# A change to a kernel

A Trainium2 kernel in raw Bass. Each change is traced through the code before it is run; then its result is given, and at the end why.

## The inputs

From the reference program:

~~~python
D_MODEL = 1024
BATCH = 1
SEQ = 512
DEPTH = 1
HEAD_DIM = 128
HEADS_PER_GROUP = 4
DILATION_GROUPS = ((128, 1), (512, 4), (2048, 16))
N_GROUPS = 3
ATT_WIDTH = HEADS_PER_GROUP * HEAD_DIM
QKV_WIDTH = N_GROUPS * ATT_WIDTH
BAND_BLOCK = 128
LRU_WIDTH = D_MODEL
LRU_BLOCKS = 16
LRU_BLOCK_DIM = LRU_WIDTH // LRU_BLOCKS
CONV_WIDTH = 4
LRU_C = 8.0
N_BRANCHES = 2
NORM_EPS = 1e-6
NEG_INF = -1e30
SPLIT_SIZES = (QKV_WIDTH, QKV_WIDTH, QKV_WIDTH, ATT_WIDTH, LRU_WIDTH, LRU_WIDTH, N_BRANCHES * D_MODEL)
IN_WIDTH = 3 * QKV_WIDTH + ATT_WIDTH + 2 * LRU_WIDTH + N_BRANCHES * D_MODEL
DEPTH_2 = 2
GRID_W = 64
CTX_LEN = 256
D_MIX = D_MODEL
N_MIXERS = 4
GROUP_W = D_MIX // N_MIXERS
N_PARTS = 10
D_IN = N_PARTS * GROUP_W
CONV_A_K = 31
DIFF_HEADS = 4
DIFF_DQK = GROUP_W // (2 * DIFF_HEADS)
DIFF_DV = 2 * DIFF_DQK
ROPE_HALF = DIFF_DQK // 2
ROPE_BASE = 10000.0
Q_BLOCK = 128
CHUNK = 128
SG_GROUPS = 4
SG_DIM = GROUP_W // SG_GROUPS
CONV_D_K = 3
D_FF = 4 * D_MODEL
def setup_inputs(seed=0):
    out = dict(first_inputs(seed))
    for name, value in second_inputs(seed + 1).items():
        if name != "x":
            out[name + "_2"] = value
    return out
def setup_inputs(seed=0):
    import zlib
    import numpy as np
    out = dict(_drawn_inputs(seed))
    spreads = {}
    factors = {'b_mod': 3.873,
     'g_pre': 3.011,
     'conv_b': 6.335,
     'b_rg': 60.387,
     'b_ig': 48.782,
     'g_post': 3.747,
     'conv_a_b_2': 8.0,
     'ln_a_g_2': 7.551,
     'ln_a_b_2': 64.0,
     'lam_q1_2': 4.619,
     'lam_k1_2': 6.512,
     'lam_q2_2': 8.0,
     'lam_k2_2': 8.0,
     'subln_g_2': 7.421,
     'sg_ln_g_2': 8.0,
     'sg_ln_b_2': 64.0,
     'sg_b_2': 7.877,
     'norm2_g_2': 4.059}
    for name, (base, spread) in spreads.items():
        noise = np.random.default_rng([zlib.crc32(name.encode()), seed]).standard_normal(out[name].shape)
        drawn = base * np.exp(spread * noise) if base else spread * noise
        out[name] = __import__('jax').numpy.asarray(drawn.astype(out[name].dtype))
    for name, factor in factors.items():
        out[name] = (out[name] * factor).astype(out[name].dtype)
    return out
~~~

## The kernel

This version passes the check below. Parts that the changes do not touch are left out, as marked.

~~~python
import math
from contextlib import ExitStack
import numpy as np
import concourse.bass as bass
from concourse import mybir
F32 = mybir.dt.float32
F32R = mybir.dt.float32r
ACT = mybir.ActivationFunctionType
ALU = mybir.AluOpType
AX_X = mybir.AxisListType.X
P = 128
D = 1024
KT = D // P
T = 512
TC = 256
DH = 128
EPS = 1e-6
TX = T + TC
NEG = -1e30
CW = 256
WF = KT * CW
L2 = 2
GW = 256
TAPS_A = 31
FF = 4096
NFB = FF // D
XPA = TX + 60
XPD = TX + 4
CONV_STEPS = 2 * TAPS_A
QSCALE = 32 ** -0.5
W_IN_ORDER = (0, 1, 2, 3, 4, 6, 5, 8, 9, 7)
Y_ORDER = (4, 5, 6, 7, 0, 1, 2, 3)
# ... lines 33 to 40 left out
QK_AT, V_AT, G_AT = (0, 7, 14, 17), (3, 10), (6, 13)
C_L = C_WO + N_WO
N_WIN, N_WOUT, N_FF = 10, 4, 8 * NFB
# ... lines 44 to 96 left out
class Plan:
    def __init__(self, l):
        self.per = 5 if l == 0 else 4
        self.units = 4 * self.per
        self.cut = 3 * self.per
# ... lines 102 to 104 left out
    def start(self, v):
        return self.a + 3 * v if v < self.cut else self.b + 3 * (v - self.cut)
    def scores(self, v):
        return self.start(v) - 3
    def turned(self, v):
        return self.start(v) + 2
# ... lines 111 to 116 stand in the diff
    def __init__(self, nc, base):
        self.nc, self.base = nc, ceil32(base)
    def at(self, name, shape, kb, dt=F32):
        n = 4
        for s in shape[1:]:
            n *= s
        assert self.base + int(kb * 1024) + n <= self.nc.sbuf_usable_end, name
        return self.nc.alloc_sbuf_tensor_at(name, list(shape), dt, offset=self.base + int(kb * 1024))
class Chain:
    def __init__(self, eng, sem):
        self.eng, self.sem, self.n = eng, sem, 0
    def link(self, ins):
        ins.then_inc(self.sem, 1)
        self.n += 1
        self.eng.wait_ge(self.sem, self.n)
# ... lines 132 to 136 left out
class Side:
    def __init__(self, sem, name, w, st, bc, sd, rs, nt):
        self.w, self.nj = w, w // P
# ... lines 140 to 143 left out
        self.scaled, self.high, self.shifted, self.low = (
            sem(f"{name}_{x}") for x in ("scaled", "high", "shifted", "low"))
def tile(ap, i):
    return ap[:, bass.ds(i, 1), :].rearrange("p o t -> p (o t)")
def build(nc, wst, mst, cbt, vec, xrs, xin, cin, gst, cst, msk, rop, row, sgw, sgb, out):
    with ExitStack() as ctx:
        m = Map(nc, nc.sbuf_base)
        def sem(name):
            return ctx.enter_context(nc.semaphore(name))
# ... lines 153 to 162 left out
        cT = m.at("cT", [P, KT, TC], 76)
# ... lines 164 to 188 left out
        coef = [scol(16), scol(16)]
# ... lines 190 to 194 left out
        sv_sum, sv_mean, sv_sq, sv_sd, sv_rs = (scol(6) for _ in range(5))
        assert cols[0] <= 512
        banks = ctx.enter_context(nc.psum_tensor("banks", [P, 8, 512], F32))
        acc = banks[:, 0:4, :].rearrange("p (c b) t -> p c (b t)", c=2)
        aux = banks[:, 4:8, :]
        flat = banks[:].rearrange("p a b -> p (a b)")
        ctx_acc = banks[:, 1, :].rearrange("p (c t) -> p c t", c=2)
# ... lines 202 to 236 left out
        ntc = m.at("ntc", [P, 3, TC], 204.84375)
        nsq1 = m.at("nsq1", [P, KT, TC], 152)
        hch = m.at("hch", [P, KT, TC], 128, F32R)
        hcl = m.at("hcl", [P, KT, TC], 136, F32R)
        rope = m.at("rope", [P, 2, T], 90.5)
# ... lines 242 to 247 stand in the diff
        yca = m.at("yca", [P, 2, TX], 144)
        aconv = m.at("aconv", [P, 2, XPA - 30], 150.5)
# ... lines 250 to 252 left out
        svn = m.at("svn", [P, 6, GW], 156.75)
        ug = m.at("ug", [P, 2, TX], 162.75)
        cx = m.at("cx", [P, 2, XPD], 168.75)
        sqm = m.at("sqm", [P, 2, TX], 174.8125)
# ... lines 257 to 268 left out
        stack = [m.at(f"stack{b}", [P, 4, TX], 60 + 12 * b, F32R) for b in range(2)]
# ... lines 270 to 274 left out
        relu = m.at("relu", [P, 2, TX], 192)
# ... lines 276 to 287 left out
        acc_ready = [sem(f"acc_ready{c}") for c in range(2)]
        acc_free = [sem(f"acc_free{c}") for c in range(2)]
# ... lines 290 to 295 left out
        x_kept, x_again = sem("x_kept"), sem("x_again")
        stacked = [sem(f"stacked{b}") for b in range(2)]
        x_back = [sem(f"x_back{b}") for b in range(2)]
        SX = Side(sem, "x_norm", T, aux[:, 3, 0:4], aux[:, 1, 0:T], sdx, rsx, ntx)
        SC = Side(sem, "c_norm", TC, aux[:, 0, 0:2], aux[:, 2, 0:TC], sdq, rsq, ntc)
# ... lines 301 to 304 left out
        lru_ps, lru_ri, lru_ta, lru_z, lru_sq, lru_out, lru_hi, lru_lo = (
            sem(f"lru_{x}") for x in ("ps", "ri", "ta", "z", "sq", "out", "hi", "lo"))
# ... lines 307 to 311 left out
        mix_done, mxh_done, mxl_done = sem("mix_done"), sem("mxh_done"), sem("mxl_done")
        x_done, post_scaled = sem("x_done"), sem("post_scaled")
# ... lines 314 to 320 stand in the diff
            sem(f"ln_{x}") for x in ("mean", "cen", "sq", "st", "sd", "rs", "bc", "t", "fin", "gelu"))
        sv_cen, sv_squared, sv_root = (sem(f"sv_{x}") for x in ("cen", "squared", "root"))
# ... lines 323 to 333 stand in the diff
        n_mix, n_ff, c_mix, c_ff = [], [], [], []
        for l in range(L2):
            n_mix.append(Norm(SX, True))
# ... lines 337 to 412 left out
        def layer(pe, l, gemm, norm_sums, norm_spread, wait_low, weights, step):
# ... lines 414 to 416 left out
            nj = 6 if l == 0 else 4
            p = PLAN[l]
            u0 = p.u0
            def rotated(b, n):
                for c in range(2):
                    pe.wait_ge(acc_free[c], n + 1)
                for c in range(2):
                    last = pe.matmul(aux[:, 2 * b + c, :], perm, qk[b][:, c, 0:T], start=True, stop=True)
                last.then_inc(rot, 1)
            def by_token(n, s, blocks, place, at):
                wh, wl = (w.rearrange("p (k f) -> p k f", k=KT) for w in (whi[s][:], wlo[n % W_RING][:]))
                for i, b in enumerate(blocks):
                    hi, lo, o = (hxh, hxl, P * b) if b < 4 else (hch, hcl, P * (b - 4))
                    for k in range(KT):
                        at(KT * i + k)
                        pe.matmul(place(b), hi[:, k, o:o + P], wh[:, k, :], start=(k == 0), stop=False)
                        pe.matmul(place(b), lo[:, k, o:o + P], wh[:, k, :], start=False, stop=False)
                        last = pe.matmul(place(b), hi[:, k, o:o + P], wl[:, k, :], start=False, stop=(k == KT - 1))
                return last
            def scores(v):
# ... lines 437 to 443 stand in the diff
                    pe.wait_ge(q_e, u0 + v)
                if v == p.cut:
# ... lines 446 to 497 left out
            def variances():
                pe.wait_ge(m_sq, l + 1)
# ... lines 500 to 521 left out
            def fill(g):
                for v in range(p.units):
                    if g == p.scores(v):
                        scores(v)
                    if g == p.values(v):
                        values(v)
                    if g == p.turned(v):
                        turn(v)
                if g == p.mean:
                    means()
                if g == p.sums:
                    variances()
                if g == p.spread:
                    spread()
                if g == p.mix:
                    s_mixed()
# ... lines 538 to 548 stand in the diff
                elif j == 4:
                    weights(base + 4)
                    for c in range(2):
# ... lines 552 to 558 stand in the diff
                n = base + j
# ... lines 560 to 579 stand in the diff
                fill(g)
            def o_turned(c):
                pe.wait_ge(o_n, 2 * l + c + 1)
                pe.wait_ge(q_on, u0 + p.units)
# ... lines 584 to 587 left out
            gemm(base, 0, own, ready=lambda k: pe.wait_ge(y_lo, KT * l + Y_ORDER.index(k) + 1),
                 between={(0, 0): lambda: o_turned(0), (0, 2): lambda: o_turned(1)}, order=Y_ORDER)
# ... lines 590 to 593 left out
            if l == 0:
# ... lines 595 to 600 left out
                for c in range(2):
# ... lines 602 to 607 left out
                    last.then_inc(acc_ready[c], 1)
                n += 1
                weights(n)
                for k in range(KT):
                    if k == 4:
                        norm_sums(SX, n_ff[0], nsq2)
                    wait_low(SC, c_ff[0], k)
# ... lines 615 to 634 left out
            for b in range(0, NFB):
                for kind in range(2):
                    for i in range(4):
# ... lines 638 to 640 left out
                        if l == 0 and n == base + N_FF - 1:
# ... lines 642 to 647 left out
                            for c in range(2):
# ... lines 649 to 652 left out
                                last.then_inc(acc_ready[c], 1)
                            norm_spread(SX, n_mix[1])
                            continue
                        ready = None
                        if (kind, i) == (1, 0):
                            ready = lambda k: pe.wait_ge(f_lo, KT * b + (KT * NFB * l + k + 1))
                        gemm(n, i % 2, hid if kind else own, ready=ready)
        def layer_act(act, l, split, norm_square, norm_root, norm_high, mod_shift):
            base = C_L + l * N_L
            two = l == 0
            wx = TX if two else T
            nj = wx // P
            p = PLAN[l]
            u0 = p.u0
            act.wait_ge(lam_s, l + 1)
            act.activation(lam_x, lam_p, ACT.Exp).then_inc(lam_e, 1)
            def high(b):
                w = TX if two or b else T
                act.wait_ge(roped, 4 * l + 2 * b + 2)
                act.activation(qk_h[b][:, :, 0:w], qk[b][:, :, 0:w], ACT.Copy).then_inc(qk_hi, 1)
            for j, (dst, func) in enumerate(((av, ACT.Copy), (sigt, ACT.Sigmoid), (qk[0], ACT.Copy),
                                             (qk[1], ACT.Copy),
# ... lines 675 to 683 stand in the diff
                        act.activation(dst[:, c, 0:T], acc[:, c, 0:T], func)
                        ins = act.activation(dst[:, c, T:TX], acc[:, c, T:TX], func, scale=QSCALE)
                    elif j == 1 and two:
                        act.activation(dst[:, c, 0:T], acc[:, c, 0:T], func)
                        ins = act.activation(dst[:, c, T:TX], acc[:, c, TX:TX + TC], func)
# ... lines 689 to 715 stand in the diff
                    if j == 6:
                        act.wait_ge(qk_kept[1], 32 * (l + 1))
# ... lines 718 to 728 stand in the diff
            def upto(g):
                while done[0] + 8 < g and done[0] < 80:
# ... lines 731 to 750 left out
            def scaled(v):
# ... lines 752 to 758 left out
            def out(v):
# ... lines 760 to 764 left out
                act.activation(ptd[:, v % 2, 0:w], turned[:, 0:w], ACT.Copy).then_inc(q_pt, 1)
            def square_o(c):
                act.wait_ge(q_on, u0 + p.units * (c + 1) // 2)
                act.activation(osq[:, 0:nj, :], onat[:, 0:nj, c * P:(c + 1) * P], ACT.Square).then_inc(o_sq, 1)
# ... lines 769 to 773 left out
            def run(v0, v1):
                for part in range(2):
                    exp(v0, part)
                for v in range(v0, v1):
                    if v + 1 < v1:
                        exp(v + 1, 0)
                    if v > v0:
                        scaled(v - 1)
                    if v + 1 < v1:
                        exp(v + 1, 1)
                    if p.turned(v) < 80:
                        out(v)
            run(0, p.cut)
            scaled(p.cut - 1)
            act.wait_ge(acc_free[1], base + 7)
            for j in range(nj):
# ... lines 790 to 803 stand in the diff
            act.wait_ge(m_st, l + 1)
            act.activation(lnd[:, 0:nj], ps_st[:, 0:nj], ACT.Sqrt, bias=epsc, scale=1.0 / GW).then_inc(m_sd, 1)
# ... lines 806 to 816 left out
            def y_high(i):
# ... lines 818 to 822 left out
                elif k in (6, 7):
                    act.wait_ge(acc_free[1], base + N_WIN)
# ... lines 825 to 835 left out
            act.wait_ge(acc_ready[1], base + N_WIN)
# ... lines 837 to 886 left out
            def ff(b, end=False):
                for i in range(2):
                    for s in range(2):
                        n = 8 * b + (base + 2 * i + s)
                        for c in range(2):
                            t = 4 * i + 2 * s + c
                            f0 = KT * b + (KT * NFB * l + t)
                            act.wait_ge(acc_ready[c], n + 1)
                            act.wait_ge(f_sq, f0 + 1)
                            act.activation(relu[:, c, 0:wx], acc[:, c, 0:wx], ACT.Relu).then_inc(acc_free[c], 1)
# ... lines 897 to 900 left out
                            ins.then_inc(f_hi, 1)
                        split(n + 2)
                for i in range(4):
                    if end and i < 3:
# ... lines 905 to 910 stand in the diff
                ff(b, end=(b == NFB - 1))
            n = base + N_FF - 1
            if l == 0:
                for c in range(2):
                    act.wait_ge(x_free, c + 1)
                    if c:
# ... lines 917 to 925 stand in the diff
                    act.wait_ge(acc_free[c], n + 1)
                    norm_square(SX, xT, nsqf, KT - 2 + c)
                norm_root(SX, n_fin)
        def layer_dve(dve, link, l, split, norm_inverse, norm_scale, modulate, modulation, coefficients):
            base = C_L + l * N_L
            two = l == 0
            wx = TX if two else T
            nj = wx // P
# ... lines 934 to 938 left out
            dve.tensor_reduce(lam_p, scr.rearrange("p (i d) -> p i d", i=2), AX_X, ALU.add).then_inc(lam_s, 1)
            dve.wait_ge(lam_e, l + 1)
# ... lines 941 to 947 left out
            def rotate(b):
                src, scale = qk[b], (QSCALE, 1.0)[b]
                dve.wait_ge(ld_rope[l], 16)
                dve.wait_ge(rot, 2 * l + b + 1)
                for c in range(2):
# ... lines 953 to 957 left out
                    dve.tensor_tensor(src[:, c, 0:T], src[:, c, 0:T], tmp[:, 0:T], ALU.add).then_inc(roped, 1)
            def low(b):
                w = TX if two or b else T
                dve.wait_ge(qk_hi, 2 * l + b + 1)
                dve.tensor_tensor(qk_l[b][:, :, 0:w], qk[b][:, :, 0:w], qk_h[b][:, :, 0:w].bitcast(F32), ALU.subtract
                                  ).then_inc(qk_lo, 1)
            taps = [0]
            def conv(count):
                for _ in range(min(count, CONV_STEPS - taps[0])):
                    tap, c = taps[0] // 2, taps[0] % 2
                    w = vcol(f"caw{l}", c * TAPS_A + tap, 1)
                    if tap == 0:
                        ins = dve.tensor_scalar(aconv[:, c, 0:wc], gpad[:, c, 0:wc], w, vcol(f"cab{l}", c, 1),
                                                ALU.mult, ALU.add)
                    else:
                        dve.wait_ge(conv_step, CONV_STEPS * l + taps[0] - 1)
                        ins = dve.scalar_tensor_tensor(aconv[:, c, 0:wc], gpad[:, c, tap:tap + wc], w,
                                                       aconv[:, c, 0:wc], ALU.mult, ALU.add)
                    ins.then_inc(conv_step, 1)
                    taps[0] += 1
# ... lines 978 to 983 stand in the diff
                        for o, d, w in ((0, 15, T), (T, T + 45, TC))[:2 if two else 1]:
# ... lines 985 to 1005 stand in the diff
                    ins = dve.memset(cx[:, :, o:o + w], 0.0)
                ins.then_inc(cx_zero, 1)
            def evict(j, c):
                n = base + j
                if j == 5 and c:
                    cx_pads()
# ... lines 1012 to 1021 stand in the diff
                    ins = dve.tensor_tensor(dconv[:, c, 0:T], acc[:, c, 0:T], dconv[:, c, 0:T], ALU.mult)
                    if two and c:
                        ins = dve.tensor_tensor(dconv[:, :, T + 2:T + 2 + TC], ctx_acc, dconv[:, :, T + 2:T + 2 + TC],
# ... lines 1025 to 1031 stand in the diff
                for tap in range(3):
                    for c in range(2):
                        w = vcol(f"cdw{l}", 3 * c + tap, 1)
# ... lines 1035 to 1075 left out
            def sub_norm(c):
# ... lines 1077 to 1079 left out
                for h in range(2):
                    d = c * P + 64 * h
                    o3 = onat[:, 0:nj, d:d + 64]
                    link(dve.tensor_tensor(o3, o3, ors[:, o + h:o + 2 * nj:2].rearrange("p (g o) -> p g o", o=1)
                                           .to_broadcast([P, nj, 64]), ALU.mult))
                    ins = dve.scalar_tensor_tensor(o3, o3, 1.0 - lam_init,
# ... lines 1086 to 1107 stand in the diff
                for o, so, w in ((0, 0, T), (T, T + 30, TC))[:2 if two else 1]:
                    ins = dve.tensor_tensor(yca[:, c, o:o + w], aconv[:, c, so:so + w], score[:, o:o + w], ALU.subtract)
            ins.then_inc(m_cen, 1)
# ... lines 1111 to 1121 stand in the diff
            dve.wait_ge(m_bc, l + 1)
# ... lines 1123 to 1128 stand in the diff
                if i:
                    dve.wait_ge(s_out, 2 * l + 1)
                dve.wait_ge(sg_bias, 2 * l + 2)
                dve.scalar_tensor_tensor(tmp[:, 0:wx].rearrange("p (j q) -> p j q", q=P),
                                         ps[:, 0:wx].rearrange("p (j q) -> p j q", q=P), vcol(f"sgg{l}", c, 1),
                                         bsg[:, c:c + 1, :].to_broadcast([P, nj, P]), ALU.mult, ALU.add
# ... lines 1135 to 1143 stand in the diff
                src = {4: ug, 6: dconv, 0: yca}.get(k - c)
                x = src[:, c, 0:T] if src is not None else y_att[c][:, 0:T]
                o = T + 2 if src is dconv else T
                xc = src[:, c, o:o + TC] if src is not None else y_att[c][:, T:TX]
# ... lines 1148 to 1160 left out
            def residual(t, c, part, segs, done):
                for z in segs:
                    dst, o, w = ((xT, 0, T), (cT, T, TC))[z]
# ... lines 1164 to 1172 left out
            for j in range(N_WOUT - 1):
                n = base + j
                for c in range(2):
                    dve.wait_ge(acc_ready[c], n + 1)
# ... lines 1177 to 1179 left out
            def last_x(c):
                dve.wait_ge(acc_ready[c], n + 1)
# ... lines 1182 to 1199 left out
            def ff(b, end=False):
                for i in range(2):
                    for s in range(2):
                        n = 8 * b + (base + 2 * i + s)
                        for c in range(2):
# ... lines 1205 to 1207 left out
                            dve.tensor_tensor(fsq[:, c, 0:wx], relu[:, c, 0:wx], relu[:, c, 0:wx], ALU.mult
                                              ).then_inc(f_sq, 1)
                            dve.wait_ge(f_sq, f0 + 3)
                            dve.wait_ge(f_hi, f0 + 1)
# ... lines 1212 to 1215 left out
                            ins.then_inc(f_lo, 1)
                        split(n + 2)
                        ff_modulation(b, 2 * i + s)
                for i in range(4):
                    n = 8 * b + (base + 4 + i)
                    if end and two and i == 3:
# ... lines 1222 to 1225 left out
                        for c in range(2):
                            dve.wait_ge(acc_ready[c], n + 1)
                            residual(KT - 2 + c, c, 1, (1,), acc_free[c])
                        for c in range(2):
# ... lines 1230 to 1235 stand in the diff
                        dve.wait_ge(acc_ready[c], n + 1)
                        residual(2 * i + c, c, 1, both, acc_free[c])
                    if not (end and (not two and i > 1)):
# ... lines 1239 to 1246 left out
        def _(sync):
# ... lines 1248 to 1251 left out
            def load_w(n):
                sync.wait_ge(acc_ready[1], n - W_RING + 1)
# ... lines 1254 to 1270 left out
            sync.wait_ge(acc_ready[1], N_FIRST)
# ... lines 1272 to 1277 left out
            def keep_x(l):
                if l:
                    sync.wait_ge(x_free, 2)
                else:
                    sync.wait_ge(x_done, KT)
# ... lines 1283 to 1304 stand in the diff
                                       qk_dram[l][2 * b + part, h // 2, rows_, 0:w].rearrange("(i d) t -> d i t", i=2)
                                       ).then_inc(stacked[h % 2], 16)
            def bring_back(l, part):
                p = PLAN[l]
                sync.wait_ge(q_s, p.u0 + p.per * (3 + part))
                k = slice(6, KT) if part else slice(0, 6)
                sync.dma_start(xT[:, k, :], x_dram[l][:, k, :]).then_inc(x_back[part], 16)
                if part and l == 0:
                    sync.dma_start(cT[:], cin).then_inc(x_back[1], 16)
            for n in range(N_CHUNKS):
# ... lines 1315 to 1318 left out
                if n == C_PB:
                    sync.wait_ge(acc_ready[1], C_PB)
# ... lines 1321 to 1327 left out
                    load_w(n + W_RING)
                if l >= 0 and j == 2:
# ... lines 1330 to 1336 stand in the diff
                    bring_back(l, j // 9)
            for k in range(KT):
# ... lines 1339 to 1342 left out
        def _(pool):
            def add_square(d, q, sq, k):
                pool.wait_ge(d.squared, KT * q.i + k + 1)
                if k > 1:
                    pool.wait_ge(d.added, q.a + k - 1)
                pool.tensor_tensor(sq[:, 0, :], sq[:, 0, :], sq[:, k, :], ALU.add).then_inc(d.added, 1)
            def context_low(q, turns=range(KT)):
                for k in turns:
                    pool.wait_ge(SC.shifted, KT * q.m + k + 1)
                    pool.tensor_tensor(hcl[:, k, :], ntc[:, k % 3, :], hch[:, k, :].bitcast(F32), ALU.subtract
                                       ).then_inc(SC.low, 1)
            def add_squares(d, q, sq):
                for k in range(1, KT - 1):
                    add_square(d, q, sq, k)
# ... lines 1357 to 1359 left out
            pool.wait_ge(acc_ready[1], C_PB)
            pool.dma_start(cT[:], cin).then_inc(ld_ctx, 16)
# ... lines 1362 to 1365 left out
            context_low(c_mix[0], range(4))
            add_square(SX, n_post, nsq, 5)
            context_low(c_mix[0], range(4, KT))
            add_square(SX, n_post, nsq, 6)
# ... lines 1370 to 1377 stand in the diff
                pool.dma_start(bsg[:], sgb[l]).then_inc(ld_sg, 16)
                for k in range(1, KT - 1):
                    if l == 0:
                        add_square(SC, c_ff[0], nsqc, k)
# ... lines 1382 to 1386 left out
        def _(pe):
            def gemm(n, s, rhs, first=False, ready=None, between={}, order=tuple(range(KT)), at=None, fill=None):
                weights(n)
                steps = [(k, c) for k in order for c in range(2)] if ready else \
                    [(k, c) for c in range(2) for k in order]
                for k, c in steps:
                    if (c, k) in between:
                        between[c, k]()
                    if fill:
                        fill(n, KT * c + k)
                    if k == order[0] and not first:
                        pe.wait_ge(acc_free[c], n if at is None else n - 3 if n < 6 else n - 1)
                    if ready and c == 0:
                        ready(k)
                    last = step(n, s, k, c, rhs, order, at and (lambda r: at(n, c)))
                    if k == order[-1]:
                        last.then_inc(acc_ready[c], 1)
            def norm_sums(d, q, sq, slot=KT - 1):
                pe.wait_ge(d.added, q.a + KT - 2)
                for j in range(d.nj):
                    pe.matmul(d.st[:, j:j + 1], sq[:, 0, j * P:(j + 1) * P], ones[:, 0:1], start=(j == 0), stop=False,
                              skip_group_check=True)
                pe.wait_ge(d.squared, KT * (q.i + 1))
                for j in range(d.nj):
                    last = pe.matmul(d.st[:, j:j + 1], sq[:, slot, j * P:(j + 1) * P], ones[:, 0:1], start=False,
                                     stop=True, skip_group_check=True)
                last.then_inc(d.summed, 1)
            def norm_spread(d, q):
                pe.wait_ge(d.inverted, q.i + 1)
                for j in range(d.nj):
                    last = pe.matmul(d.bc[:, j * P:(j + 1) * P], d.rs[:, j:j + 1].to_broadcast([P, P]), ident,
                                     start=True, stop=True)
                last.then_inc(d.spread, 1)
            def wait_low(d, q, k):
                pe.wait_ge(d.low, KT * q.m + k + 1)
# ... lines 1422 to 1435 left out
            def fill(n, i):
                attend(pe, 16 * (n - FILLED) + i)
# ... lines 1438 to 1528 left out
        def _(act):
# ... lines 1530 to 1532 left out
            def split(n):
                if n < 5:
                    act.wait_ge(w_next[n - N_FIRST], 16)
                else:
                    act.wait_ge(w_loaded[n % W_RING], 16 * ((n - 5) // W_RING) + 16)
                if n > N_FIRST:
                    act.wait_ge(acc_ready[1], n - 1 if n > 5 else n - 3)
                act.activation(whi[n % 2 if n > N_FIRST else n][:], raw[w_place(n)][:], ACT.Copy).then_inc(w_hi, 1)
            def norm_square(d, src, sq, k):
                act.activation(sq[:, k, :], src[:, k, :], ACT.Square).then_inc(d.squared, 1)
            def norm_root(d, q):
                act.wait_ge(d.summed, q.i + 1)
                act.activation(d.sd, d.st, ACT.Sqrt, bias=epsc, scale=1.0 / D).then_inc(d.rooted, 1)
            def norm_high(d, q, hi, k, shift):
                act.wait_ge(d.scaled, KT * q.m + k + 1)
                act.activation(hi[:, k, :], d.nt[:, k % 3, :], ACT.Identity, bias=shift).then_inc(d.high, 1)
                if d is SC:
                    act.wait_ge(d.high, KT * q.m + k + 1)
                    act.activation(d.nt[:, k % 3, :], d.nt[:, k % 3, :], ACT.Identity, bias=shift).then_inc(d.shifted, 1)
            def mod_shift(part, k, z):
                o = mod2_0 + 2 * (3 * KT * part + k) + z
                return small[:, o:o + 1]
# ... lines 1555 to 1584 left out
            def evict(n, c):
                act.wait_ge(acc_ready[c], n + 1)
                if n in G_AT:
                    dst = att[:, 2 * G_AT.index(n) + c, :]
                elif n in range(V_AT[0], G_AT[0]) or n in range(V_AT[1], G_AT[1]):
                    p = n // V_AT[1]
                    dst = vb[p][:, n - V_AT[p], 2 * c:2 * c + 2, :].rearrange("p a d -> p (a d)")
                else:
                    h = sum(n >= i for i in QK_AT) - 1
                    dst = qkb[h % 2][:, 2 * (n - QK_AT[h]) + c, :]
# ... lines 1595 to 1689 left out
        def _(dve):
            chain = Chain(dve, dve_step)
            link = chain.link
            def split(n):
                r = w_place(n)
                dve.wait_ge(w_hi, n + 1 - N_FIRST)
                dve.tensor_tensor(wlo[r][:], raw[r][:], whi[n % 2 if n > N_FIRST else n][:].bitcast(F32), ALU.subtract
                                  ).then_inc(w_lo, 1)
# ... lines 1698 to 1714 left out
            def norm_inverse(d, q):
                dve.wait_ge(d.rooted, q.i + 1)
                dve.reciprocal(d.rs, d.sd).then_inc(d.inverted, 1)
            def norm_scale(d, q, src, k, scale):
                if k == 0:
                    dve.wait_ge(d.spread, q.i + 1)
                if k >= 3:
                    dve.wait_ge(d.low, KT * q.m + k - 2)
                dve.scalar_tensor_tensor(d.nt[:, k % 3, :], src[:, k, :], scale, d.bc, ALU.mult, ALU.mult
                                         ).then_inc(d.scaled, 1)
# ... lines 1725 to 1728 left out
            def mod_shift(part, k, z):
                o = mod2_0 + 2 * (3 * KT * part + k) + z
                return small[:, o:o + 1]
# ... lines 1732 to 1914 left out
def layout(inp):
# ... lines 1916 to 1932 left out
    for l in range(L2):
        parts = _columns(inp["w_in_2"][l], CW)
# ... lines 1935 to 2015 left out
~~~

## The check

Each version is built for the chip and then run in the instruction-level simulator with its race detector on. The run must end, and the outputs must be finite and agree with the reference within bounds. A version can fail by a data race, a semaphore race, a deadlock, NaN or inf, wrong values, a read of memory that it has not written, or a refusal by the build. The simulator fills memory that was never written with NaN and refuses most reads of bytes that still belong to an earlier tile.

## Change 1, to the kernel above

~~~diff
--- before.py
+++ after.py
@@ -111,6 +111,9 @@
     def values(self, v):
         return self.start(v) + 4
 PLAN = [Plan(_l) for _l in range(L2)]
+STACKED = ((0, 1, 0, 1), (0, 1, 1, 0))
+def stacks_in(l, h):
+    return (24 * l + (16, 0, 24)[h]) if h in (0, 2) else 8 * (2 * l + h // 2 + 1)
 def ceil32(n):
     return (n + 31) // 32 * 32
 class Map:
@@ -242,6 +245,7 @@
         rows = m.at("rows", [P, 192], 95.25)
         nsq2 = m.at("nsq2", [P, KT, T], 144)
         nsqc = m.at("nsqc", [P, KT, TC], 160)
+        nsqm = m.at("nsqm", [P, KT, TC], 136)
         nsq3 = m.at("nsq3", [P, KT - 1, T], 192)
         nsqf = m.at("nsqf", [P, KT, T], 176)
         gpad = m.at("gpad", [P, 2, XPA], 144)
@@ -314,7 +318,7 @@
         ld_ctx, ld_vec = sem("ld_ctx"), sem("ld_vec")
         ld_sg = sem("ld_sg")
         ld_rope, ld_rows = ([sem(f"ld_{x}{l}") for l in range(L2)] for x in ("rope", "rows"))
-        lam_s, lam_e, lam_ok = sem("lam_s"), sem("lam_e"), sem("lam_ok")
+        lam_s, lam_e = sem("lam_s"), sem("lam_e")
         glu, cx_zero, conv_step = sem("glu"), sem("cx_zero"), sem("conv_step")
         rot, roped = sem("rot"), sem("roped")
         m_mean, m_cen, m_sq, m_st, m_sd, m_rs, m_bc, m_t, m_fin, gelus = (
@@ -323,11 +327,12 @@
         s_nat, s_mix, s_out, sg_bias = (sem(x) for x in ("sg_nat", "sg_mix", "sg_out", "sg_bias"))
         pads, d_step, d_taps = sem("pads"), sem("d_step"), sem("d_taps")
         y_hi, y_lo = sem("y_hi"), sem("y_lo")
+        ctx_out = sem("ctx_out")
         q_s, q_m, q_e, q_w, q_t, q_pt, q_o, q_on = (
             sem(f"diff_{x}") for x in ("s", "m", "e", "w", "t", "pt", "o", "on"))
         o_sq, o_var, o_sd, o_n, o_t = (sem(f"sub_{x}") for x in ("sq", "var", "sd", "n", "t"))
         sg_added = sem("sg_added")
-        f_relu, f_hi, f_sq, f_lo = (sem(f"ff_{x}") for x in ("relu", "hi", "sq", "lo"))
+        f_hi, f_sq, f_lo = (sem(f"ff_{x}") for x in ("hi", "sq", "lo"))
         qk_hi, qk_lo = sem("qk_hi"), sem("qk_lo")
         stored = sem("stored")
         n_pre, n_post = Norm(SX, True), Norm(SX, False)
@@ -437,7 +442,7 @@
                 h, j = v // p.per, v % p.per
                 st = stack[h % 2]
                 if j == 0:
-                    pe.wait_ge(stacked[h % 2], 16 * 8 * (2 * l + h // 2 + 1))
+                    pe.wait_ge(stacked[h % 2], 16 * stacks_in(l, h))
                 if v == 0:
                     pe.wait_ge(roped, 4 * l + 4)
                 else:
@@ -538,11 +543,10 @@
             for j in range(5):
                 rhs = XC if j in (3, 4) or l == 0 and j > 1 else X
                 if j == 0:
-                    gemm(base, 0, rhs, first=(l == 0), ready=lambda k: wait_low(SX, n_mix[l], k))
+                    gemm(base, 0, rhs, first=(l == 0), ready=lambda k: wait_low(SX, n_mix[l], k),
+                         between={(0, 5): lambda: norm_sums(SC, c_mix[1], nsqm)} if l else {})
                 elif j == 1 and l:
-                    gemm(base + 1, 1, rhs, between={(1, 4): lambda: norm_sums(SC, c_mix[1], nsqc)})
-                elif j == 2 and l:
-                    gemm(base + 2, 0, rhs, between={(0, 4): lambda: norm_spread(SC, c_mix[1])})
+                    gemm(base + 1, 1, rhs, between={(0, 1): lambda: norm_spread(SC, c_mix[1])})
                 elif j == 3:
                     wait_low(SC, c_mix[l], KT - 1)
                     gemm(base + 3, 1, rhs, between={(0, 3): lambda: rotated(0, base + 2)})
@@ -552,7 +556,7 @@
                         pe.wait_ge(acc_free[c], base + 4)
                         by_token(base + 4, 0, (3 * c, 3 * c + 1, 3 * c + 2),
                                  lambda b: acc[:, c, CW * (b - 3 * c):CW * (b - 3 * c) + CW],
-                                 lambda i: rotated(1, base + 3) if (c, i) == (0, 9) else None).then_inc(acc_ready[c], 1)
+                                 lambda i: rotated(1, base + 3) if (c, i) == (0, 3) else None).then_inc(acc_ready[c], 1)
                 else:
                     gemm(base + j, j % 2, rhs)
             for j in range(5, N_WIN):
@@ -560,20 +564,24 @@
                 weights(n)
                 if j == 5:
                     per = 3 if l == 0 else 2
-                    pe.wait_ge(acc_free[1], n)
+                    def at(i):
+                        if (c, i) == (0, 2 * per):
+                            pe.wait_ge(acc_free[1], n)
+                        if i % per == 0:
+                            fill(8 * c + i // per)
                     for c in range(2):
                         pe.wait_ge(acc_free[c], n)
                         by_token(n, 1, (2 * c, 2 * c + 1, 4 + c)[:per],
                                  lambda b: acc[:, c, CW * (b % 2):CW * (b % 2) + CW] if b < 4 else ctx_acc[:, b - 4, :],
-                                 lambda i: fill(8 * c + i // per) if i % per == 0 else None).then_inc(acc_ready[c], 1)
+                                 at).then_inc(acc_ready[c], 1)
                     continue
                 for c in range(2):
                     for k in range(KT):
                         fill(16 * (j - 5) + 8 * c + k)
                         if k == 0:
                             pe.wait_ge(acc_free[c], n)
-                        if k == 0 and c == 0:
-                            pe.wait_ge(acc_free[1], n)
+                        if k == 0 and c == 0 and l == 0:
+                            pe.wait_ge(ctx_out, j - 5)
                         last = step(n, j % 2, k, c, own, at=lambda r: ctx_acc[:, c, :] if r[2] else acc[:, c, 0:T])
                     last.then_inc(acc_ready[c], 1)
             for g in range(80, 90):
@@ -675,9 +683,8 @@
                                              (vnat[:].rearrange("p (c i) f -> p c (i f)", c=2), ACT.Copy))):
                 n = base + j
                 wj = TX if two or j in (3, 4) else T
-                if j == 2 and l:
-                    for k in range(4):
-                        norm_high(SC, c_mix[1], hch, k, mod_shift(0, k, 1))
+                if j > 2:
+                    high(j - 3)
                 for c in range(2):
                     act.wait_ge(acc_ready[c], n + 1)
                     if j == 2 and two:
@@ -689,27 +696,23 @@
                     else:
                         ins = act.activation(dst[:, c, 0:wj], acc[:, c, 0:wj], func)
                     ins.then_inc(acc_free[c], 1)
-                    if j == 2 and l and c == 0:
+                    if j == 1 and l and c == 0:
                         for k in range(4, KT):
                             norm_high(SC, c_mix[1], hch, k, mod_shift(0, k, 1))
-                    if j > 2 and c == 0:
-                        high(j - 3)
                 if j == 0 and l:
-                    for k in range(KT):
-                        act.wait_ge(acc_free[k % 2], base - 4 + k // 2 + 1)
-                        norm_square(SC, cT, nsqc, k)
-                if j == 1 and l:
-                    norm_root(SC, c_mix[1])
+                    for k in range(4):
+                        norm_high(SC, c_mix[1], hch, k, mod_shift(0, k, 1))
                 split(n + 2)
             def evict(j, c):
                 n = base + j
                 if j == 5:
                     act.wait_ge(qk_kept[0], 32 * (l + 1))
+                    act.wait_ge(stacked[0], 16 * stacks_in(l, 0))
                     act.wait_ge(acc_ready[c], n + 1)
-                    ins = act.activation(svn[:, 2 * c:2 * c + 2, :].rearrange("p b f -> p (b f)"), acc[:, c, 0:T], ACT.Copy)
                     if two and c:
-                        ins = act.activation(svn[:, 4:6, :], ctx_acc, ACT.Copy)
-                    ins.then_inc(acc_free[c], 1)
+                        act.activation(svn[:, 4:6, :], ctx_acc, ACT.Copy).then_inc(ctx_out, 1)
+                    act.activation(svn[:, 2 * c:2 * c + 2, :].rearrange("p b f -> p (b f)"), acc[:, c, 0:T], ACT.Copy
+                                   ).then_inc(acc_free[c], 1)
                 elif j < 8:
                     dst = (ug, cx)[j - 6]
                     o = 1 if j == 7 else 0
@@ -718,11 +721,10 @@
                     if j == 7:
                         act.wait_ge(cx_zero, l + 1)
                     act.wait_ge(acc_ready[c], n + 1)
-                    ins = act.activation(dst[:, c, o:o + T], acc[:, c, 0:T], ACT.Copy)
                     if two and c:
-                        o = T + (3 if j == 7 else 0)
-                        ins = act.activation(dst[:, :, o:o + TC], ctx_acc, ACT.Copy)
-                    ins.then_inc(acc_free[c], 1)
+                        oc = T + (3 if j == 7 else 0)
+                        act.activation(dst[:, :, oc:oc + TC], ctx_acc, ACT.Copy).then_inc(ctx_out, 1)
+                    act.activation(dst[:, c, o:o + T], acc[:, c, 0:T], ACT.Copy).then_inc(acc_free[c], 1)
                 if c and j < 9:
                     split(n + 2)
             done = [0]
@@ -790,14 +792,14 @@
                 ins = act.activation(svn[:, j, :], svn[:, j, :], ACT.Gelu_apprx_tanh, accum_out=sv_sum[:, j:j + 1])
             ins.then_inc(gelus, 1)
             act.activation(ug[:, :, 0:wx], ug[:, :, 0:wx], ACT.Gelu_apprx_tanh).then_inc(gelus, 1)
-            square_o(0)
             upto(p.mean)
+            act.wait_ge(m_cen, l + 1)
+            act.activation(sqm[:, :, 0:wx], yca[:, :, 0:wx], ACT.Square).then_inc(m_sq, 1)
             act.wait_ge(sv_cen, l + 1)
             for j in range(nj):
                 ins = act.activation(svq[:, j, :], svn[:, j, :], ACT.Square, accum_out=sv_sq[:, j:j + 1])
             ins.then_inc(sv_squared, 1)
-            act.wait_ge(m_cen, l + 1)
-            act.activation(sqm[:, :, 0:wx], yca[:, :, 0:wx], ACT.Square).then_inc(m_sq, 1)
+            square_o(0)
             act.wait_ge(sv_squared, l + 1)
             act.activation(sv_sd[:, 0:nj], sv_sq[:, 0:nj], ACT.Sqrt, bias=epsc, scale=1.0 / GW).then_inc(sv_root, 1)
             upto(p.sums)
@@ -905,6 +907,8 @@
                         for c in range(2):
                             act.wait_ge(acc_free[c], 8 * b + base + 4 + i + 1)
                             norm_square(SX, xT, (nsq3, nsqf)[l], 2 * i + c)
+                            if two:
+                                norm_square(SC, cT, nsqm, 2 * i + c)
                     if not (end and (l == L2 - 1 and i > 1 or i == 3)):
                         split(8 * b + (base + 4 + i + 2))
             for b in range(NFB):
@@ -917,9 +921,13 @@
                         act.wait_ge(SX.added, n_mix[1].a + 1)
                     act.activation(nsq3[:, 1 if c else KT - 2, :], xT[:, KT - 2 + c, :], ACT.Square).then_inc(SX.squared, 1)
                 norm_root(SX, n_mix[1])
+                for c in range(2):
+                    act.wait_ge(acc_free[c], n + 1)
+                    norm_square(SC, cT, nsqm, KT - 2 + c)
                 act.wait_ge(coefs, 3)
                 for k in range(KT):
                     norm_high(SX, n_mix[1], hxh, k, mod_shift(0, k, 0))
+                norm_root(SC, c_mix[1])
                 split(n + 2)
             else:
                 for c in range(2):
@@ -978,6 +986,9 @@
             for j in range(5):
                 n = base + j
                 if j == 1:
+                    if l:
+                        k = KT - 1
+                        norm_scale(SC, c_mix[1], cT, k, coef[0][:, 2 * k + 1:2 * k + 2])
                     dve.wait_ge(pads, l + 1)
                     for c in range(2):
                         dve.wait_ge(acc_free[c], n + 1)
@@ -985,21 +996,21 @@
                             ins = dve.tensor_tensor(gpad[:, c, d:d + w], av[:, c, o:o + w], sigt[:, c, o:o + w], ALU.mult)
                         ins.then_inc(glu, 1)
                     dve.wait_ge(glu, 2 * l + 2)
-                    if l:
-                        norm_inverse(SC, c_mix[1])
+                if j == 0 and l:
+                    for k in range(KT - 1):
+                        norm_scale(SC, c_mix[1], cT, k, coef[0][:, 2 * k + 1:2 * k + 2])
                 if j == 2:
-                    if l:
-                        for k in range(KT):
-                            conv(1)
-                            norm_scale(SC, c_mix[1], cT, k, coef[0][:, 2 * k + 1:2 * k + 2])
-                    else:
-                        conv(13)
+                    conv(13 if two else 11)
                 if j > 2:
                     rotate(j - 3)
+                    if j == 4:
+                        split(n + 1)
                     low(j - 3)
-                    conv(7 if two else 9)
-                split(n + 2)
+                    conv((7, 9)[j - 3] if two else 11)
+                if j != 3:
+                    split(n + 2)
             def cx_pads():
+                dve.wait_ge(stacked[0], 16 * stacks_in(l, 0))
                 for b in range(2):
                     dve.wait_ge(qk_kept[b], 32 * (l + 1))
                 for o, w in ((0, 1), (T + 1, 2), (TX + 3, 1))[:3 if two else 2]:
@@ -1012,10 +1023,11 @@
                 if j == 8:
                     dve.wait_ge(acc_free[1], n)
                     dve.wait_ge(acc_ready[c], n + 1)
-                    ins = dve.tensor_tensor(cx[:, c, 1:1 + T], acc[:, c, 0:T], cx[:, c, 1:1 + T], ALU.mult)
                     if two and c:
-                        ins = dve.tensor_tensor(cx[:, :, T + 3:T + 3 + TC], ctx_acc, cx[:, :, T + 3:T + 3 + TC], ALU.mult)
-                    ins.then_inc(acc_free[c], 1)
+                        dve.tensor_tensor(cx[:, :, T + 3:T + 3 + TC], ctx_acc, cx[:, :, T + 3:T + 3 + TC], ALU.mult
+                                          ).then_inc(ctx_out, 1)
+                    dve.tensor_tensor(cx[:, c, 1:1 + T], acc[:, c, 0:T], cx[:, c, 1:1 + T], ALU.mult
+                                      ).then_inc(acc_free[c], 1)
                 if j == 9:
                     dve.wait_ge(d_taps, 2 * l + 2)
                     dve.wait_ge(acc_ready[c], n + 1)
@@ -1025,7 +1037,12 @@
                                                 ALU.mult)
                     ins.then_inc(acc_free[c], 1)
                 if c and j < 8:
-                    split(n + 2)
+                    due[0] = n + 2
+            due = [None]
+            def weights_due():
+                if due[0] is not None:
+                    split(due[0])
+                due[0] = None
             def short_conv():
                 wd = XPD - 2 if two else T
                 dve.wait_ge(acc_free[1], base + 9)
@@ -1086,22 +1103,21 @@
                                                    rows[:, 0:64].rearrange("p (o d) -> p o d", o=1).to_broadcast([P, nj, 64]),
                                                    ALU.mult, ALU.mult)
                 ins.then_inc(o_n, 1)
-            def run(v0, v1, count, late=()):
+            def run(v0, v1, more=0, late=()):
                 maxima(v0)
                 for v in range(v0, v1):
                     if v + 1 < v1:
                         maxima(v + 1)
+                    weights_due()
                     combine(v)
-                    conv(count)
+                    if v0 == 0:
+                        conv(3 if v < more else 2)
                     if v in late:
                         late[v]()
-            run(0, p.cut, 3)
+            run(0, p.cut, CONV_STEPS - taps[0] - 2 * p.cut)
             conv(CONV_STEPS)
             def by_row(col):
                 return col[:, 0:nj].rearrange("p (j o) -> p j o", o=1).to_broadcast([P, nj, GW])
-            dve.wait_ge(gelus, 2 * l + 1)
-            link(dve.tensor_scalar(sv_mean[:, 0:nj], sv_sum[:, 0:nj], 1.0 / GW, None, ALU.mult))
-            dve.tensor_tensor(svn[:, 0:nj, :], svn[:, 0:nj, :], by_row(sv_mean), ALU.subtract).then_inc(sv_cen, 1)
             upto(p.mean)
             dve.wait_ge(m_mean, l + 1)
             for c in range(2):
@@ -1111,11 +1127,16 @@
             for c in range(2):
                 dve.scalar_tensor_tensor(bsg[:, c, :], score[:, 1024 + P * c:1024 + P * c + P], vcol(f"sgb{l}", c, 1),
                                          bsg[:, c, :], ALU.mult, ALU.add).then_inc(sg_bias, 1)
+            dve.wait_ge(gelus, 2 * l + 1)
+            link(dve.tensor_scalar(sv_mean[:, 0:nj], sv_sum[:, 0:nj], 1.0 / GW, None, ALU.mult))
+            dve.tensor_tensor(svn[:, 0:nj, :], svn[:, 0:nj, :], by_row(sv_mean), ALU.subtract).then_inc(sv_cen, 1)
+            weights_due()
             sub_sums(0)
             dve.wait_ge(sv_root, l + 1)
             link(dve.reciprocal(sv_rs[:, 0:nj], sv_sd[:, 0:nj]))
             dve.tensor_tensor(snat[:, 0:nj, :], svn[:, 0:nj, :], by_row(sv_rs), ALU.mult).then_inc(s_nat, 1)
             upto(p.sums)
+            weights_due()
             dve.wait_ge(m_sd, l + 1)
             dve.reciprocal(lnr[:, 0:nj], lnd[:, 0:nj]).then_inc(m_rs, 1)
             upto(p.spread)
@@ -1123,6 +1144,7 @@
             for c in range(2):
                 dve.tensor_tensor(yca[:, c, 0:wx], yca[:, c, 0:wx], score[:, 0:wx], ALU.mult).then_inc(m_t, 1)
             upto(p.mix)
+            weights_due()
             dve.wait_ge(gelus, 2 * l + 2)
             for i, (c, ps) in enumerate(((1, score), (0, turned))):
                 dve.wait_ge(s_mix, 2 * l + i + 1)
@@ -1135,9 +1157,10 @@
                                          ).then_inc(sg_added, 1)
                 dve.wait_ge(sg_added, 2 * l + i + 1)
                 dve.tensor_tensor(ug[:, c, 0:wx], tmp[:, 0:wx], ug[:, c, 0:wx], ALU.mult).then_inc(s_out, 1)
-            run(p.cut, p.units, 0, late={p.cut: short_conv, p.cut + 1: lambda: split(base + N_WIN),
+            run(p.cut, p.units, late={p.cut: short_conv, p.cut + 1: lambda: split(base + N_WIN),
                                          p.cut + 2: lambda: sub_norm(0)})
             upto(89)
+            weights_due()
             def y_low(i):
                 k = Y_ORDER[i]
                 c = k % 2
@@ -1230,6 +1253,7 @@
                             dve.wait_ge(acc_free[c], n + 1)
                         coefficients(1)
                         modulate(SX, n_mix[1], xT, hxh, hxl, 0, 0)
+                        norm_inverse(SC, c_mix[1])
                         split(n + 2)
                         continue
                     for c in range(2):
@@ -1283,22 +1307,28 @@
                 sync.dma_start(x_dram[l], xT[:]).then_inc(x_kept, 16)
             def keep_qk(l, b):
                 w = TX if l == 0 or b else T
-                sync.wait_ge(qk_lo, 2 * l + b + 1)
+                if b == 0:
+                    sync.wait_ge(x_kept, 16 * (l + 1))
+                    sync.wait_ge(SX.low, KT * (n_mix[l].m + 1))
+                    sync.wait_ge(SC.scaled, KT * (c_mix[l].m + 1))
                 for part, src in enumerate((qk_h[b], qk_l[b])):
+                    sync.wait_ge((qk_hi, qk_lo)[part], 2 * l + b + 1)
+                    for i in range(4):
+                        if STACKED[b][i] == part:
+                            for e in range(2):
+                                sync.dma_start(stack[0][32 * i:32 * i + 32, 2 * b + e, 0:w].bitcast(F32),
+                                               src[32 * e:32 * e + 32, 0, 0:w].bitcast(F32)).then_inc(stacked[0], 16)
                     sync.dma_start(qk_dram[l][2 * b + part, :, :, 0:w].rearrange("c p t -> p c t"), src[:, :, 0:w].bitcast(F32)
                                    ).then_inc(qk_kept[b], 16)
             def load_stack(l, h):
                 p = PLAN[l]
                 if h < 2:
-                    sync.wait_ge(x_kept, 16 * (l + 1))
-                    sync.wait_ge(SX.low, KT * (n_mix[l].m + 1))
-                    sync.wait_ge(SC.scaled, KT * (c_mix[l].m + 1))
                     for b in range(2):
                         sync.wait_ge(qk_kept[b], 32 * (l + 1))
                 else:
                     sync.wait_ge(q_s, p.u0 + p.per * (h - 1))
                 rows_ = slice(64 * (h % 2), 64 * (h % 2) + 64)
-                for b, parts in enumerate(((0, 1, 0, 1), (0, 1, 1, 0))):
+                for b, parts in enumerate(STACKED):
                     w = TX if l == 0 or b else T
                     for i, part in enumerate(parts):
                         sync.dma_start(stack[h % 2][32 * i:32 * i + 32, 2 * b:2 * b + 2, 0:w].bitcast(F32),
@@ -1330,7 +1360,6 @@
                     keep_qk(l, 0)
                 if l >= 0 and j == 3:
                     keep_qk(l, 1)
-                    load_stack(l, 0)
                 if l >= 0 and 3 < j < 7:
                     load_stack(l, j - 3)
                 if l >= 0 and j in (7, 9):
@@ -1370,8 +1399,9 @@
             add_squares(SX, n_mix[0], nsq2)
             for l in range(L2):
                 if l:
-                    add_squares(SX, n_mix[1], nsq3)
-                    add_squares(SC, c_mix[1], nsqc)
+                    for k in range(1, KT - 1):
+                        add_square(SX, n_mix[1], nsq3, k)
+                        add_square(SC, c_mix[1], nsqm, k)
                     context_low(c_mix[1])
                 pool.wait_ge(roped, 4 * l + 4)
                 pool.dma_start(wsT[:], sgw[l]).then_inc(ld_sg, 16)
~~~

### Trace

1. Inventory, in diff order.
- `STACKED`: the part for each i; `stacks_in`: targets for `stacked[0]` and `stacked[1]`.
- `nsqm`: 8 KiB at offset 136, the same bytes as `hcl`.
- `lam_ok` and `f_relu` go; `ctx_out` arrives.
- `scores`: new stacked target.
- PE j=0, 1, 2: the context norm's sums and spread move earlier (aux banks 0 and 2). `rotated(1)` moves from 9 to 3.
- PE j=5: the `acc_free[1]` wait moves to i = 2*per. For j≥6 `ctx_out` replaces `acc_free[1]`, in layer 0 only.
- ACT: `high` precedes eviction, context highs move, context copies signal `ctx_out`, `sqm` and `square_o(0)` are reordered, and the FF end squares `cT`.
- DVE: context scales move to j=0 and 1, splits are deferred through `due`, conv counts change, the `svn` mean comes later, and `norm_inverse(SC)` moves to the FF end.
- sync: `stack[0]` is filled from SBUF. pool: the SX and SC adds interleave.

2. Do the stacked counts agree? `keep_qk` takes each of four i once over both parts, with two e: 8 DMAs per b, 16 per layer. Head 2 adds 8. So head 0 needs 24l+16 and head 2 needs 24l+24, as coded. Heads 1 and 3 need 8(2l+1) and 8(2l+2) on `stacked[1]`. All are full multiples of 16 per DMA, which is what the Trainium skill's DMA page requires before data counts as landed. Values: the old source was channel h//2=0, rows 0:64 split as "(i d)". The new one is `src[32 * e:32 * e + 32, 0, 0:w]` into `2 * b + e`, the same mapping.

3. Can `stack[0]` (60 to 72 KiB) overwrite `xT` too soon? The waits on `x_kept`, `SX.low` and `SC.scaled` moved to `keep_qk(l, 0)`, before its first DMA. `load_stack(l, 1)` follows on the same sequencer, so it inherits them. The call of `keep_x` is in unseen lines; everything printed after the j==2 test leaves it only earlier lines. Sources: part 0 waits `qk_hi`, part 1 waits `qk_lo`. ACT at j=5 and `cx_pads` now wait for all 16 copies before reusing that space.

4. Does the new `stacked[0]` wait deadlock ACT at j=5? It needs `low(1)`. DVE j=4 does `rotate(1)`, `split(base+5)`, `low(1)`. `rotate(1)` needs PE's `rotated(1)` at token step (0,3), which needs both `acc_free` ≥ base+4, from ACT j=3. ACT's split(base+5) ends its j=3, and `high(1)` opens its j=4 after `roped` 4l+4. No arrow points back. DVE splits run base+2, +3, +4, nothing at j=3, then +5 and +6: none lost. The same walk for `high(0)`: PE (0,3) of j=3, `rotate(0)`, `high(0)`, then eviction.

5. The context norm at the end of layer 0. ACT squares `cT` slots 0 to 5 after `acc_free` for kind 1, i=0..2. Could `nsqm` clobber a live `hcl`? Each of those waits follows all kind 0 matmuls, PE's last `hcl` readers. Could `hid` lie there? Its address is unseen, but `hid` is written in blocks 0 to 2 while `hcl` is still wanted by the next block, so they cannot overlap in the passing code.

6. Pool: SX k, SC k for k=1..6. SX k=6 needs the seventh SX square; before it stands SC k=5, needing six SC squares, all from i<3. PE's SX sums then proceed and ACT's `norm_root(SX)` returns. SC squares 6 and 7 follow after `acc_free[c]` n+1, then SC k=6. `norm_root(SC)` waits on PE at (0,5) of base1, which needs `SX.low` up to k=4 and weights(base1), split at i=2. ACT issued all SX highs earlier, so there is no cycle. ACT's split(base1+1) follows, and DVE's `norm_inverse(SC)` precedes its own split.

7. Layer 1, j=0: DVE scales k=0..6. k=0 waits the spread at (0,1) of base+1, whose weights are split already. k=6 waits low count 4, so ACT's highs 0..3 at the end of j=0 suffice. k=7 waits count 5: high 4 comes in ACT j=1 after c=0, and DVE does k=7 at j=1. It holds. Were this one loop through k=7 at j=0, DVE would still reach it, since base+1 is split. Pool's `hcl` writes follow sums, root, inverse, spread and scale, so `nsqm` is dead by then. `ntc` (from 204.84) overlaps `nsq3` slot 6, whose reader, pool k=6, precedes `SX.summed`. Aux bank 2 is reused by `rotated(1)` after `wait_low(SC, ..., KT - 1)`.

8. `ctx_out` in layer 0: ACT raises it to 1, 2, 3 for j=5, 6, 7 and DVE to 4 for j=8. PE waits 1..4 at j=6..9. DVE's increment needs PE to have passed the wait for 3, so no wait can be met by a foreign increment. `ctx_acc` is bank 1, `acc` c=0 is bank 0 and c=1 bank 2 for T columns. PE writes bank 1 only after the context copy; bank 2 is still guarded by `acc_free[1]` at c=1. Layer 1 has no context there, so dropping that wait exposes nothing. The last increment on each in-order engine covers the earlier context write for `cx` readers.

9. PE j=5: c=0 writes banks 0 and 1, freed by `acc_free[0]`. Bank 3 from j=4 may be used by the attention scratch. The wait at i=2*per comes before `fill(2)`, so only fills 0 and 1 lack it. Whether `scores(0)` falls at 0 or 1 depends on `a`, in left-out lines 102 to 104. No printed line shows it does. `c` inside `at` is the loop variable, current at each call.

10. Deferred splits: c=1 of j=5, 6, 7 is evicted past g=16, 32, 48; weights j+2 are wanted at g=32, 48, 64. In `run` a call comes every 3 steps, so one slot cannot be overwritten. For base+9, calls follow `sv_cen` and `upto(p.sums)`; before them DVE waits for the mean at `p.mean` and for gelus, which ACT raises after `scaled(p.cut - 1)`. That holds if `p.mean` is below 64, also unseen, though four or five units still follow by 90. The late split of base+10 comes after.

11. Conv: layer 0 does 13+7+9=29, then 30+3 over 15 trips, 62. Layer 1 does 33, then 24+5 over 12 trips, 62. The reordered block: DVE centres `yca`, then `svn`; ACT squares `sqm`, then `svq`, then `square_o(0)`; DVE reaches `sub_sums(0)` after both producers' inputs. The orders agree. `lam_ok` and `f_relu` appear in no printed use; lines 941 to 947 are unseen.

12. Weighing: no printed line yields a fault. What remains open is the plan's constants for bank 3 and the deferred split. The riskiest new access is `nsqm` over `hcl`, closed by `act.wait_ge(acc_free[c], 8 * b + base + 4 + i + 1)` on one side and the chain `summed` to `shifted` on the other. The forecast is that the version will pass.

Verdict before the run: it passes the check (chance of passing: 77 in 100).

### Result

The version passed the check.

## Why change 1 passed

A near version deadlocked:

~~~text
DeadlockException: Deadlock detected!
simulate(): machine quiescent with 54 timeline(s) still parked — deadlock:
  core 0 I-14019: parked on SemWait { wait: SyncWait { sync_type: semaphore, id: 155, ant_name: Some("c_norm_scaled"), wait_mode: sem_ge_imm, wait_value: Some(21), wait_reg: None }, receive_overhead_ns: 8 }
  core 0 I-16756: parked on SemWait { wait: SyncWait { sync_type: semaphore, id: 127, ant_name: Some("acc_free1"), wait_mode: sem_ge_imm, wait_value: Some(94), wait_reg: None }, receive_overhead_ns: 7 }
[cut]
~~~

From that version to this one:

~~~diff
--- before.py
+++ after.py
@@ -987,4 +987,7 @@
                 n = base + j
                 if j == 1:
+                    if l:
+                        k = KT - 1
+                        norm_scale(SC, c_mix[1], cT, k, coef[0][:, 2 * k + 1:2 * k + 2])
                     dve.wait_ge(pads, l + 1)
                     for c in range(2):
@@ -995,8 +998,5 @@
                     dve.wait_ge(glu, 2 * l + 2)
                 if j == 0 and l:
-                    for k in range(4):
-                        norm_scale(SC, c_mix[1], cT, k, coef[0][:, 2 * k + 1:2 * k + 2])
-                if j == 1 and l:
-                    for k in range(4, KT):
+                    for k in range(KT - 1):
                         norm_scale(SC, c_mix[1], cT, k, coef[0][:, 2 * k + 1:2 * k + 2])
                 if j == 2:
~~~

The easiest break is DVE in layer 1. ACT at j=1 evicts c=0, then runs `norm_high(SC, c_mix[1], hch, k, mod_shift(0, k, 1))` for k=4 to 7, and only then evicts c=1 and raises `acc_free[1]`. So all four scales must be issued before DVE's `dve.wait_ge(acc_free[c], n + 1)` for c=1. The passing version scales k=0 to 6 at j=0 and k=7 at the head of j=1, above that wait.

The near version put `for k in range(4, KT)` below that wait. Its message shows `c_norm_scaled` wanted at 21. With two earlier rounds of eight, this is 16+5, so k=4. In the printed code that value fits only ACT's `norm_high`, since sync waits on it at multiples of eight. `acc_free1` wanted at 94 would be base+2 if layer 1's base is 92, which no printed line fixes; it is likely DVE's wait. PE's gemm of base+2 can wait for the same value, and the message names no engine. ACT waits for the scale, and DVE for the eviction behind it.

k=7 also needs low 5, whose high ACT issues after c=0. DVE can wait for that at the head of j=1, since nothing of ACT's up to there needs DVE's later work. The deciding rule comes from the code: each queue stops at its first unmet wait.

The trace in hindsight. The forecast was right. Step 7 decided it: it counted k=6 against low 4 and k=7 against low 5, and both recount correctly. It closed with "It holds" without quoting DVE's `acc_free[1]` wait, ahead of which k=7 must stand, so the riskiest ordering was only partly closed. Step 12 ranked `nsqm` over `hcl` above it. Steps 9 and 10 rested on the left-out start constants, step 5 on the unseen address of `hid`, and step 11 on unseen uses of `lam_ok`. The pass settles those doubts for this build in the simulator; it says nothing about the chip.

To carry over. When per-slice work of one engine is moved between the halves of another engine's eviction, check that every slice it consumes is issued before the producer's own wait on the later half, and that each slice's buffer-free wait can be met at that point.
